# A change to a kernel

A Trainium2 kernel in raw Bass. Each change is traced through the code before it is run; then its result is given, and at the end why.

## The inputs

From the reference program:

~~~python
D_MODEL = 1024
BATCH = 1
SEQ = 512
DEPTH = 1
HEAD_DIM = 64
NORM_EPS = 1e-6
RWKV_HEADS = 8
RWKV_WIDTH = RWKV_HEADS * HEAD_DIM
LORA_DECAY = 64
LORA_AAA = 64
LORA_GATE = 128
RWKV_COLS = 3 * RWKV_WIDTH + LORA_DECAY + LORA_AAA + LORA_GATE
RWKV_SPLITS = (RWKV_WIDTH, 2 * RWKV_WIDTH, 3 * RWKV_WIDTH,
               3 * RWKV_WIDTH + LORA_DECAY, 3 * RWKV_WIDTH + LORA_DECAY + LORA_AAA)
RWKV_GN_EPS = 64e-5
CONV_WIDTH = 512
CONV_K = 3
CONV_COLS = 3 * CONV_WIDTH
ATTN_GROUPS = ((128, 1), (512, 4), (2048, 16))
HEADS_PER_GROUP = 4
ATTN_HEADS = HEADS_PER_GROUP * len(ATTN_GROUPS)
ATTN_WIDTH = ATTN_HEADS * HEAD_DIM
ATTN_COLS = 3 * ATTN_WIDTH
ATTN_OUT_WIDTH = HEADS_PER_GROUP * HEAD_DIM
ALIBI_MAX_EXP = 8.0
N_BRANCH = 3
GATE_COLS = N_BRANCH * D_MODEL
IN_COLS = RWKV_COLS + CONV_COLS + ATTN_COLS + GATE_COLS
IN_SPLITS = (RWKV_COLS, RWKV_COLS + CONV_COLS, RWKV_COLS + CONV_COLS + ATTN_COLS)
D_FF = ((8 * D_MODEL + 767) // 768) * 256
~~~

The reference program's inputs, by name, type and shape:

~~~text
x: float32 [1, 512, 1024]
norm_mix_pre: float32 [1, 1024]
norm_mix_post: float32 [1, 1024]
norm_ffn_pre: float32 [1, 1024]
norm_ffn_post: float32 [1, 1024]
w_in: float32 [1, 1024, 8704]
rwkv_mu: float32 [1, 1792]
rwkv_w0: float32 [1, 512]
rwkv_w_up: float32 [1, 64, 512]
rwkv_a0: float32 [1, 512]
rwkv_a_up: float32 [1, 64, 512]
rwkv_g_up: float32 [1, 128, 512]
rwkv_k_k: float32 [1, 512]
rwkv_k_a: float32 [1, 512]
rwkv_r_k: float32 [1, 8, 64]
rwkv_ln_w: float32 [1, 512]
rwkv_ln_b: float32 [1, 512]
conv_w: float32 [1, 3, 512]
w_branch: float32 [1, 1280, 1024]
w_out: float32 [1, 1024, 1024]
w_ffn_in: float32 [1, 1024, 5632]
w_ffn_out: float32 [1, 2816, 1024]
~~~

## The kernel

This version passes the check below. Parts that the changes do not touch are left out, as marked.

~~~python
import math
from contextlib import ExitStack
import concourse.bass as bass
from concourse import mybir
def hybrid_layer(nc, x, norm_mix_post, norm_ffn_pre, norm_ffn_post, w_in, rwkv_w_up, rwkv_a_up, rwkv_g_up,
                 rwkv_ln_w, rwkv_ln_b, w_branch, w_out, w_ffn_in, w_ffn_out, x_t, channel_params, out, spill):
    F = mybir.dt.float32
    R = mybir.dt.float32r
    I32 = mybir.dt.int32
    ALU = mybir.AluOpType
    ACT = mybir.ActivationFunctionType
    AX = mybir.AxisListType.X
    P = 128
    SEQ, D = x.shape[1], x.shape[2]
# ... lines 15 to 18 left out
    NH = RW // HD
    NJ = RW // P
    CW = 512
    CJ = CW // P
    HG, NG, NK = 4, 3, 2
    DILATION = (1, 4, 16)
    AJ = HG * NG * HD // P
# ... lines 26 to 32 left out
    CONV_T = 0
# ... lines 34 to 40 left out
    PITCH = SEQ + PAD
    LEVELS = 6
# ... lines 43 to 51 left out
    S_ATT = N_WIN + 1
    S_MERGE = [N_WIN] + [S_ATT + g for g in range(1, N_MERGE)]
    S_OUT = N_WIN + N_MERGE + 1
    S_FIN = S_OUT + N_OUT
    N_PLAIN, N_SUMMED, N_LATE_DVE = 6, 3, 2
    N_MIX = N_FIN - N_PLAIN
    S_FOUT = S_FIN + N_PLAIN
    N_SLOTS = S_FOUT + N_FOUT
    C_MU = 0
    C_W0 = C_MU + RT
    C_A0 = C_W0 + NJ
    C_KK = C_A0 + NJ
    C_KA = C_KK + NJ
    C_RK = C_KA + NJ
    C_CONV = C_RK + NJ
    C_PRE = C_CONV + 3 * CJ
    C_FPRE = C_PRE + KT
    N_PARAMS = C_FPRE + KT
    N_UNSCALED = 5
    N_WARM = 10
    PIECES = [(0, 1), (1, 2), (2, 3), (3, 4), (4, 6), (6, KT)]
    C_OMKA = 64
    C_BLOCK = 62
    S_X, S_SIGMA, S_Z, S_EPS, S_SCRAP = 0, 8, 16, 60, 56
    with ExitStack() as ctx:
        top = [(nc.sbuf_base + 127) // 128 * 128]
        def size(shape):
            return (4 * math.prod(shape[1:]) + 31) // 32 * 32
        def fixed(name, shape, dt=F):
            t = nc.alloc_sbuf_tensor_at(name, shape, dt, offset=top[0])
            top[0] += size(shape)
            return t
        w_raw = fixed("w_raw", [P, 2, SLOT])
        w_hi = fixed("w_hi", [P, 2, SLOT], R)
        w_lo = fixed("w_lo", [P, 2, SLOT], R)
        AT_A = top[0]
        a_hi = fixed("a_hi", [P, KT, SEQ], R)
        a_lo = fixed("a_lo", [P, KT, SEQ], R)
        ident = fixed("ident", [P, P])
# ... lines 91 to 97 stand in the diff
        AT_LORA = top[0]
        lora_up = fixed("lora_up", [P, RW])
        g_up_lo = nc.alloc_sbuf_tensor_at("g_up_lo", [P, RW], R, offset=top[0])
        g_up = fixed("g_up", [P, RW])
        params = fixed("params", [P, 68])
        stat = fixed("stat", [P, 64])
        small = fixed("small", [P, 128])
        RESIDUE = (nc.sbuf_base + 127) // 128 * 128 % 512
        ARENA = top[0] + (RESIDUE - top[0]) % 512
        def arena(name, shape, offset, dt=F):
            assert ARENA + offset + size(shape) <= nc.sbuf_usable_end, (name, offset)
            return nc.alloc_sbuf_tensor_at(name, shape, dt, offset=ARENA + offset), offset + size(shape)
        def up32(n):
            return (n + 31) // 32 * 32
        proj, AT_YC = arena("proj", [P, PROJ_T, PITCH], 0)
        AT_S = up32(RT * PITCH * 4)
        AT_C = up32((RT + CJ) * PITCH * 4)
        AT_Q = up32(ATT_T * PITCH * 4)
        y_c, AT_TAIL = arena("y_c", [P, 2, SEQ], AT_YC)
        causal, _ = arena("causal", [P, 2, P], AT_Q)
        wide_mask, _ = arena("wide_mask", [P, LEVELS, HD], AT_Q + 4 * 2 * P)
        x_ct, o = arena("x_ct", [P, KT, SEQ], AT_S)
        sq_x, o = arena("sq_x", [P, 2, SEQ], o)
        sq_sum, o = arena("sq_sum", [P, SEQ], o)
        rstd_x, o = arena("rstd_x", [P, SEQ], o)
        assert o <= AT_Q
        b_hi, o = arena("b_hi", [P, KT, SEQ], (AT_Q + 4 * 5 * P + 511) // 512 * 512, R)
        b_lo, o = arena("b_lo", [P, KT, SEQ], o, R)
        all_ones, o = arena("all_ones", [P, P], o)
        assert o <= AT_YC
        PITCH4 = 4 * PITCH
        bias_win, _ = arena("bias_win", [P, HG, 2 * P], AT_YC)
        bias_dil, AT_ROWS = arena("bias_dil", [P, HG, 2 * P], AT_TAIL)
        dist_i, o = arena("dist_i", [P, 2 * P], AT_ROWS, I32)
        dist_f, o = arena("dist_f", [P, 2 * P], o)
        late_f, o = arena("late_f", [P, 2 * P], o)
        mask_f, o = arena("mask_f", [P, 2 * P], o)
        step_i, o = arena("step_i", [P, P], AT_ROWS, I32)
        rem_i, o = arena("rem_i", [P, P], o, I32)
        step_f, o = arena("step_f", [P, P], o)
# ... lines 138 to 143 stand in the diff
        o_win, o = arena("o_win", [P, 2, SEQ], o)
        p_buf, o = arena("p_buf", [P, 4, 2 * SEQ], AT_C)
        assert o <= AT_Q
        yb_hi, o = arena("yb_hi", [P, CJ, SEQ], (up32((CONV_T + CJ) * PITCH4) + 511) // 512 * 512, R)
        yb_lo, _ = arena("yb_lo", [P, CJ, PITCH], CONV_T * PITCH4, R)
        pt_buf, o = arena("pt_buf", [P, 2, 2 * SEQ], o)
        ya_hi_last, o = arena("ya_hi_last", [P, 1, SEQ], o, R)
        assert o <= AT_S
        o_dil, o = arena("o_dil", [P, 2, SEQ], up32(ATT_T * PITCH4))
        assert o <= (ATT_T + 2) * PITCH4
        ya_hi_pair = nc.alloc_sbuf_tensor_at("ya_hi_pair", [P, 2, SEQ], R, offset=AT_LORA)
        ya_hi_next = nc.alloc_sbuf_tensor_at("ya_hi_next", [P, 1, SEQ], R, offset=AT_RUN)
        spill_buf, o = arena("spill_buf", [P, 2, 2, SEQ], AT_S)
        assert o <= AT_C
        mt, o = arena("mt", [P, NH, 4, HD], AT_C)
        bk_tok, o = arena("bk_tok", [P, 2, NJ, P], o)
        assert o <= AT_Q
        xm, o = arena("xm", [P, RT, P], AT_Q)
        sig, e = arena("sig", [P, 2, NJ, P], o)
        wt, _ = arena("wt", [P, NH, HD], o)
        cum, o = arena("cum", [P, NJ, P], e)
        tt, _ = arena("tt", [P, NH, HD], e)
        prev, o = arena("prev", [P, NJ, P], o)
        ep, o = arena("ep", [P, NJ, P], o)
        kk, e = arena("kk", [P, NJ, P], o)
        qb, _ = arena("qb", [P, NH, HD // 2], o)
        sq, o = arena("sq", [P, NJ, P], e)
        xs, _ = arena("xs", [P, NH, HD], e)
        gate_hi, e = arena("gate_hi", [P, P], o, R)
        gate_lo, _ = arena("gate_lo", [P, P], e, R)
        k2, e = arena("k2", [P, NJ, P], o)
        ar, o = arena("ar", [P, NJ, 2 * P], e)
        bkd, o = arena("bkd", [P, NJ, 2 * P], o)
        uv, o = arena("uv", [P, 2, NH, HD], o)
        assert o <= AT_YC, (o, AT_YC)
        sq_hi, _ = arena("sq_hi", [P, SEQ], AT_TAIL, R)
        rk, o = arena("rk", [P, NJ, P], AT_TAIL)
        state, o = arena("state", [P, NJ, 2, HD], o)
        g_tok, o = arena("g_tok", [P, NH, HD], o)
        y1, o = arena("y1", [P, NH, HD], o)
        sq_lo, _ = arena("sq_lo", [P, SEQ], o, R)
        y2, o = arena("y2", [P, NH, HD], o)
        g_up_hi, o = arena("g_up_hi", [P, RW], o, R)
        ln_wb, o = arena("ln_wb", [P, 2, RW], o)
        y_a, _ = arena("y_a", [P, NJ, SEQ], (o + 512 + 511) // 512 * 512)
        ya_lo, o = arena("ya_lo", [P, NJ, SEQ], (o + 512 + 511) // 512 * 512, R)
        yc_hi, o = arena("yc_hi", [P, 2, SEQ], (AT_C + 511) // 512 * 512, R)
        yc_lo, o = arena("yc_lo", [P, 2, SEQ], o, R)
# ... lines 192 to 195 left out
        g_ab, o = arena("g_ab", [P, 2, 2, 2, SEQ], max(o, AT_TAIL))
        assert o <= (AT_TAIL + 4 * (5 * NH * HD + NJ * P + 2 * RW) + 512 + 511) // 512 * 512
# ... lines 198 to 203 left out
        BLK, HALF = KT // 2 * P, SEQ // 2
# ... lines 205 to 207 left out
        for i in range(N_FORMS):
            t, o = arena(f"form_hi_{i}", [P, KT // 2, HALF], o, R)
            form_hi.append(t)
            t, o = arena(f"form_lo_{i}", [P, KT // 2, HALF], o, R)
            form_lo.append(t)
        AT_FORM = lambda i: 4 * FT * SEQ + i * 4 * KT * HALF
        x1, _ = arena("x1", [P, NT, D], o)
        squares, row_at = arena("squares", [P, D], AT_FORM(S3))
        row, _ = arena("row", [P, D], row_at)
        gain_ffn, _ = arena("gain_ffn", [P, D], AT_FORM(A22))
        f_hi, f_lo = [], []
        for i in range(2):
            t, o = arena(f"f_hi_{i}", [P, 2, SEQ], AT_FORM(i), R)
            f_hi.append(t)
            t, o = arena(f"f_lo_{i}", [P, 2, SEQ], o, R)
            f_lo.append(t)
        a_norm, _ = arena("a_norm", [P, KT, SEQ], 4 * SEQ * 6)
        s_raw, _ = arena("s_raw", [P, 4, KT // 2, HALF], 4 * SEQ * 14)
        f_gate = nc.alloc_sbuf_tensor_at("f_gate", [P, SEQ], F, offset=AT_RUN)
        f_silu = nc.alloc_sbuf_tensor_at("f_silu", [P, SEQ], F, offset=AT_RUN + 4 * SEQ)
        def turned_over(name, shape, offset, dt=F):
            assert offset + size(shape) <= 2 * 4 * KT * SEQ
            return nc.alloc_sbuf_tensor_at(name, shape, dt, offset=AT_A + offset), offset + size(shape)
        late_hi, o = turned_over("late_hi", [P, 2, 3 * BLK], 0, R)
        late_lo, o = turned_over("late_lo", [P, 2, 3 * BLK], o, R)
# ... lines 233 to 237 left out
        first_late_hi, _ = arena("first_late_hi", [P, 3 * BLK], 4 * SEQ * 8, R)
        first_late_lo, _ = arena("first_late_lo", [P, 3 * BLK], 4 * SEQ * 11, R)
        t12_raw = nc.alloc_sbuf_tensor_at("t12_raw", [P, 2 * BLK], F, offset=AT_RUN)
        t4_first, _ = arena("t4_first", [P, 2, BLK], 4 * SEQ * 18)
        t12_first, _ = arena("t12_first", [P, 2 * BLK], 4 * SEQ * 14)
        t12_second, _ = arena("t12_second", [P, 2 * BLK], 4 * SEQ * 16)
        x1_wide, o = arena("x1_wide", [P, NT, D], 0)
        z_gained, o = arena("z_gained", [P, 2, D], o)
        ps = ctx.enter_context(nc.psum_tensor("ps", [P, 8, SEQ], F))
# ... lines 247 to 254 left out
        hi_ready, lo_ready, slot_used = sem("hi_ready"), sem("lo_ready"), sem("slot_used")
# ... lines 256 to 285 left out
        mix_max, mix_exp, mix_den, spread = sem("mix_max"), sem("mix_exp"), sem("mix_den"), sem("spread")
# ... lines 287 to 321 left out
        plain_lo_landed = [[sem(f"plain_lo_landed_{b}_{half}") for half in range(2)] for b in range(2)]
# ... lines 323 to 360 left out
        def head_of(gi, hh, which):
            rows, j = slice(HD * (hh % 2), HD * (hh % 2) + HD), hh // 2
            return proj[rows, ATT_T + which * AJ + 2 * gi + j, PAD:PAD + SEQ]
# ... lines 364 to 389 left out
        QUARTER = P // 4
        STEP = DILATION[2] // STRIDE
        N_PAIRS = NK * HG // 2
        N_HEADS = NK * HG
        LEFT_BANK = [6] + [7] * (2 * N_LEFT - 2) + [6]
        def blocks(kind):
            if kind == 0:
                return [(n, k, 0) for n in range(NT) for k in range(max(0, n - 1), n + 1)]
            return [(r, r, 1 + g) for r in range(NT) for g in range(2)]
        def in_scores(kind, n, k, g):
            c = P * (n + k + 1) if kind == 0 else P * (2 * n + g - 1)
            return slice(c, c + P)
        ON_VECTOR = (4, 6, 7)
        def turned_blocks(u):
            return [b for b in blocks(u // HG) if u not in ON_VECTOR or b[2] == 1]
# ... lines 405 to 415 left out
        SUMS = NK * NT * HG
        assert SUMS == QUARTER
        top_of = lambda kind, t=slice(0, NT): small[:, 0:NK * NT * HG].rearrange("p (g t h) -> p g t h", g=NK, t=NT)[:, kind, t]
        sum_of = lambda kind, t=slice(0, NT): small[:, SUMS:SUMS + NK * NT * HG].rearrange("p (g t h) -> p g t h", g=NK, t=NT)[:, kind, t]
# ... lines 420 to 451 left out
            def link(self, ins):
                self.k += 1
                ins.then_inc(self.sem, 1)
                self.eng.wait_ge(self.sem, self.turn * self.per + self.base + self.k)
# ... lines 456 to 463 left out
        def _(sp):
# ... lines 465 to 540 left out
            for m in range(N_OUT):
                par.b = (S_OUT + m) % 2
                load(S_OUT + m, [(half2(par.b), wo[m])])
                if m == 0:
                    sp.wait_ge(slot_used, S_ATT + 1)
                    sp.dma_start(x_in[:], x[0].rearrange("(t p) d -> p t d", p=P)).then_inc(xin_loaded, 16)
                    sp.dma_start(gain_mix[:], norm_mix_post.broadcast_to((P, D))).then_inc(gains_loaded, 16)
                if m == 1:
                    sp.wait_ge(slot_used, S_OUT)
# ... lines 550 to 602 left out
        def _(pool):
# ... lines 604 to 606 left out
            def low(n, b):
                pool.wait_ge(hi_ready, n + 1)
                for q in range(LO_PARTS):
                    c = slice(q * SLOT // LO_PARTS, (q + 1) * SLOT // LO_PARTS)
                    g.tensor_tensor(w_lo[:, b, c], w_raw[:, b, c], w_hi[:, b, c].bitcast(F), ALU.subtract).then_inc(lo_ready, 1)
            for i, (k0, k1) in enumerate(PIECES):
# ... lines 613 to 617 left out
                g.tensor_tensor(w_lo[:, 0, c], w_raw[:, 0, c], w_hi[:, 0, c].bitcast(F),
                                ALU.subtract).then_inc(piece_lo_ready if k1 < KT else lo_ready, 1 if k1 < KT else LO_PARTS)
# ... lines 620 to 628 left out
            for quarter in range(4):
                rows = slice(quarter * P // 4, (quarter + 1) * P // 4)
                link(g.memset(params[rows, C_BLOCK + quarter % 2:C_BLOCK + quarter % 2 + 1], 1.0))
            for half in range(2):
                rows = slice(HD * half, HD * half + HD)
                link(g.memset(head_ones[rows, rows], 1.0))
# ... lines 635 to 637 left out
                                fill=0.0, base=inclusive, pattern=[[1, P]], channel_multiplier=-1))
            g.iota(dist_i[:], [[-1, 2 * P]], base=P, channel_multiplier=1).then_inc(dist_ready, 1)
            pool.wait_ge(lo_ready, lo_of(1))
            low(2, 0)
            for lv in range(LEVELS):
                b = 1 << lv
                nb = HD // b
                m = wide_mask[:, lv].rearrange("p (n b) -> p n b", b=b)
                link(g.affine_select(out=m, in_=m, compare_op=ALU.is_ge, fill=0.0, base=-b,
                                pattern=[[-2 * b, nb], [0, b]], channel_multiplier=1))
            low(3, 1)
            for lv in range(LEVELS):
                if lv == LEVELS // 2:
                    low(4, 0)
                b = 1 << lv
                nb = HD // b
                m = wide_mask[:, lv].rearrange("p (n b) -> p n b", b=b)
                link(g.affine_select(out=m, in_=m, compare_op=ALU.is_ge, fill=0.0, base=2 * b - 1,
                                pattern=[[2 * b, nb], [0, b]], channel_multiplier=-1))
            for half in range(2):
                r = slice(HD * half, HD * half + HD)
                link(g.tensor_copy(causal_chunk[r, 0::3], causal[r, 1:2, r].broadcast_to((HD, 2, HD))))
                link(g.tensor_copy(causal_chunk[r, 1:3], causal[r, 0:1, r].broadcast_to((HD, 2, HD))))
                link(g.tensor_copy(ident_pair[r], ident[r, r]))
                last = g.tensor_copy(level_mask[r], wide_mask[r, :, HD // 2 * half:HD // 2 * (half + 1)])
                if half == 0:
                    link(last)
            last.then_inc(consts_ready, 1)
            pool.wait_ge(consts_ready, 1)
            low(5, 1)
            with pool.Fori(3, S_REST // 2 + 1, 1) as i:
                for b in range(2):
                    low(i * 2 + b, b)
            pool.wait_ge(y_ready.sem, NT)
            pool.wait_ge(lo_ready, lo_of(S_REST // 2 * 2 + 1))
            for quarter in range(STEP):
                last = g.iota(step_i[QUARTER * quarter:QUARTER * (quarter + 1)], [[-1, STEP], [-STEP, QUARTER]], base=quarter,
                              channel_multiplier=STEP)
                if quarter < STEP - 1:
                    link(last)
# ... lines 678 to 684 stand in the diff
                                     pattern=[[1, 2 * P]], channel_multiplier=-HD))
                last = g.affine_select(out=rows, in_=rows, compare_op=ALU.is_ge, fill=0.0, base=HD - 1,
                                       pattern=[[-1, 2 * P]], channel_multiplier=HD)
                if kind < NK - 1:
                    link(last)
            last.then_inc(dist_ready, 1)
            pool.wait_ge(dist_ready, 3)
            with pool.Fori(S_REST // 2 + 1, (S_FIN + 1) // 2, 1) as i:
                for b in range(2):
                    low(i * 2 + b, b)
            def b_low(s):
                b = mix_buf(s)
                pool.wait_ge(b_hi_made.sem, b_hi_made.base + s + 1)
                g.tensor_tensor(w_lo[:, b, 0:2 * BLK], w_raw[:, b, 0:2 * BLK], w_hi[:, b, 0:2 * BLK].bitcast(F),
                                ALU.subtract).then_inc(b_lo_made.sem, 1)
            def t12_low(s):
                b = mix_buf(s)
                pool.wait_ge(t12_hi_made.sem, t12_hi_made.base + s + 1)
                g.tensor_tensor(w_lo[:, b, 2 * BLK:], t12_of(s)[:], w_hi[:, b, 2 * BLK:].bitcast(F),
                                ALU.subtract).then_inc(t12_lo_made.sem, 1)
            def late_low(s):
                pool.wait_ge(late_neg_made.sem, late_neg_made.base + s + 1 - N_LATE_DVE)
                pool.dma_start(late_lo[:, s % 2, 0:2 * BLK], w_raw[:, mix_buf(s), 2 * BLK:],
                               accum_op=ALU.add).then_inc(late_lo_landed[s % 2].sem, 16)
            low(S_FIN + 1, (S_FIN + 1) % 2)
            def sum_low(n):
                b = (S_FIN + n) % 2
                for half in range(2):
                    c = slice(half * SLOT // 2, (half + 1) * SLOT // 2)
                    pool.wait_ge(plain_neg.sem, plain_neg.base + 2 * (n - N_PLAIN + N_SUMMED) + half + 1)
                    pool.dma_start(w_lo[:, b, c], w_raw[:, b, c], accum_op=ALU.add).then_inc(plain_lo_landed[b][half], 16)
            low(S_FIN + 2, (S_FIN + 2) % 2)
            for n in range(N_PLAIN - N_SUMMED, N_PLAIN):
                sum_low(n)
            b_low(0)
            t12_low(0)
            b_low(1)
            t12_low(1)
            for n in range(N_MIX - 2):
                b_low(n + 2)
# ... lines 725 to 731 left out
        def _(act):
# ... lines 733 to 735 left out
            def high(n, loaded, b):
                act.wait_ge(raw_loaded[b], loaded)
                if not (isinstance(n, int) and n < 2):
                    act.wait_ge(slot_used, n - 1)
# ... lines 740 to 745 left out
            def z_root_of(t, turn, slots):
                if t < NT - 1:
                    act.wait_ge(z_tile_done, turn * (NT - 1) + t + 1)
                else:
                    act.wait_ge(slot_used, slots)
# ... lines 751 to 796 left out
            def rwkv(T):
# ... lines 798 to 802 left out
                def copy_tile(q):
# ... lines 804 to 809 left out
                    else:
                        act.wait_ge(slot_used, T * PER_T + (N_RWKV + k + 1))
# ... lines 812 to 928 left out
            def keep(i):
# ... lines 930 to 934 left out
                else:
                    act.wait_ge(slot_used, n + 1)
# ... lines 937 to 943 left out
            def exponents(u):
                kind, hh = u // HG, u % HG
                act.wait_ge(scores_max, u + 1)
                for t in range(NT):
                    c = slice(2 * P * t + (P if kind == 0 and t == 0 else 0), 2 * P * (t + 1))
                    last = s.activation(p_buf[:, u % 4, c], p_buf[:, u % 4, c], ACT.Exp, bias=less_top(u)[:, t:t + 1],
                                        accum_out=sum_of(kind, t)[:, hh:hh + 1])
# ... lines 951 to 985 left out
            s.activation(weights[0:HG], weights[0:HG], ACT.Exp).then_inc(mix_exp, 1)
            keep(4)
            half = KT // 2
            def gate_att(part):
                act.wait_ge(g_att_loaded[part], 16)
                c = slice(part * half, part * half + half)
# ... lines 992 to 1033 left out
            def plain_high_and_neg(n):
                b = (S_FIN + n) % 2
                act.wait_ge(raw_loaded[b], raw_value(S_FIN + n))
                act.wait_ge(slot_used, S_FIN + n - 1)
# ... lines 1038 to 1048 left out
            def b_high(m):
                b = mix_buf(m)
                act.wait_ge(mix_loaded[m % 2].sem, mix_loaded[m % 2].base + 32 * (m // 2 + 1))
                if m < 2:
                    act.wait_ge(slot_used, S_FOUT + m - 1)
# ... lines 1054 to 1056 left out
            def t12_high(m):
# ... lines 1058 to 1060 left out
                if m == 1:
                    act.wait_ge(slot_used, S_FOUT)
                s.copy(w_hi[:, mix_buf(m), 2 * BLK:], t12_of(m)[:]).then_inc(t12_hi_made.sem, 1)
            def late_high(m):
                b = mix_buf(m)
                act.wait_ge(t3_made.sem, t3_made.base + m + 1)
                if m == 1:
                    act.wait_ge(slot_used, S_FOUT)
# ... lines 1069 to 1073 left out
            def t4_high(m):
                act.wait_ge(t4_made.sem, t4_made.base + m + 1)
                if m == 1:
                    act.wait_ge(slot_used, S_FOUT)
# ... lines 1078 to 1087 left out
            def keep_q5(m):
                act.wait_ge(q5_done.sem, q5_done.base + m + 1)
                if m < 2:
                    act.wait_ge(slot_used, S_FOUT)
# ... lines 1092 to 1104 left out
            def f_high(m):
                act.wait_ge(f_act_ready, 2 * m + 2)
                if m >= 2:
                    act.wait_ge(slot_used, S_FOUT + m - 1)
# ... lines 1109 to 1174 left out
            for half in range(2):
# ... lines 1176 to 1178 left out
                else:
                    act.wait_ge(slot_used, N_SLOTS)
# ... lines 1181 to 1187 left out
        def _(dve):
# ... lines 1189 to 1203 left out
            for k in range(KT):
                dve.wait_ge(b_hi_ready, k + 1)
                v.scalar_tensor_tensor(out=b_lo[:, k], in0=x_ct[:, k], scalar=pre[k], in1=b_hi[:, k].bitcast(F),
                                       op0=ALU.mult, op1=ALU.subtract).then_inc(b_lo_ready, 1)
                for i, (k0, k1) in enumerate(PIECES):
                    if k == k1 - 1:
# ... lines 1210 to 1215 left out
                        v.tensor_tensor(w_lo[:, 1, c], w_raw[:, 1, c], w_hi[:, 1, c].bitcast(F),
                                        ALU.subtract).then_inc(second_lo_ready if k1 < KT else lo_ready, 1 if k1 < KT else LO_PARTS)
# ... lines 1218 to 1227 left out
            def unscaled_out(n):
                dve.wait_ge(slot_used, n + 1)
# ... lines 1230 to 1232 left out
            def low_part(i):
                dve.wait_ge(a_hi_ready, i + 1)
                k = slice(2 * i, 2 * i + 2)
                v.tensor_tensor(a_lo[:, k], x_ct[:, k], a_hi[:, k].bitcast(F), ALU.subtract).then_inc(a_lo_ready, 1)
            MIXED_AFTER = {N_RWKV - 3: (0, 2 * NJ), N_RWKV - 2: (2 * NJ, 3 * NJ), N_RWKV - 1: (3 * NJ, RT)}
            def mix_tokens(T, j0, j1):
# ... lines 1239 to 1250 left out
                for dst, (before, now) in parts:
                    last = v.tensor_tensor(dst, before, now, ALU.subtract)
# ... lines 1253 to 1257 left out
            slope = [2.0 ** (-8.0 * (a + 1) / (HG * NG)) for a in range(HG * NG)]
            def window_bias():
# ... lines 1260 to 1264 left out
                for hh in range(HG):
# ... lines 1266 to 1276 left out
            def dilated_bias():
                for gi in range(1, NG):
                    mask = ahead_f if DILATION[gi] == STRIDE else skip_f
                    for hh in range(HG):
                        last = v.scalar_tensor_tensor(out=bias_dil[:, hh, (gi - 1) * P:gi * P], in0=step_f[:],
                                                      scalar=-STRIDE * slope[gi * HG + hh], in1=mask[:],
# ... lines 1283 to 1294 left out
            for n in range(2, N_RWKV):
                if n < N_UNSCALED:
                    unscaled_out(n)
                else:
                    dve.wait_ge(slot_used, n + 1)
# ... lines 1300 to 1338 left out
            def gate_low(turn):
                dve.wait_ge(gate_then_hi.sem, gate_then_hi.at(turn, 1))
                v.tensor_tensor(gate_lo[:], xm[:, RT - 1], gate_hi[:].bitcast(F), ALU.subtract).then_inc(gate_lo_made.sem, 1)
            def rwkv(T):
# ... lines 1343 to 1350 left out
                if T == 0:
                    dve.wait_ge(ups_ready, 49)
                    v.tensor_tensor(g_up_lo[:], g_up[:], g_up_hi[:].bitcast(F), ALU.subtract).then_inc(ups_ready, 1)
# ... lines 1354 to 1364 left out
                v.tensor_tensor(sq_lo[:], sq[:].rearrange("p j t -> p (j t)"), sq_hi[:].bitcast(F),
                                ALU.subtract).then_inc(z_then_sq_lo.sem, 1)
# ... lines 1367 to 1372 left out
                v.tensor_tensor(prev[:], cum[:], sig[:, 0], ALU.subtract).then_inc(sums_run.sem, 1)
# ... lines 1374 to 1419 left out
                for a, hs, to, landed in LANDED:
                    rows = to.stop - to.start
                    last = v.tensor_tensor(tt[to, hs].rearrange("p h (blk c) -> p h blk c", blk=2),
                                           ps[landed, a, 0:2 * P].rearrange("p (h blk c) -> p h blk c", h=NH // 2, blk=2),
                                           params[to, C_BLOCK:C_BLOCK + 2].unsqueeze(1).unsqueeze(3).broadcast_to(
                                               (rows, NH // 2, 2, HD // 2)), ALU.mult)
# ... lines 1426 to 1474 left out
                for c in range(2):
                    last = v.tensor_tensor(y1[own[c]].rearrange("p (j e) v -> p j e v", e=2), y_ps[c],
                                           by_pair(small[own[c], 40:40 + NH]).unsqueeze(3).broadcast_to((HD, NJ, 2, HD)), ALU.subtract)
# ... lines 1478 to 1509 left out
            def softmax_input(p):
                kind = p // 2
                dve.wait_ge(scores_done, p + 1)
                for u in (2 * p, 2 * p + 1):
                    hh = u % HG
# ... lines 1515 to 1518 left out
                    if kind == 0:
                        v.scalar_tensor_tensor(out=pb[:, 0, P:2 * P], in0=sc[:, 0, P:2 * P], scalar=HD ** -0.5,
                                               in1=bias_win[:, hh, P:2 * P], op0=ALU.mult, op1=ALU.add)
                    t0 = 1 - kind
                    last = v.scalar_tensor_tensor(out=pb[:, t0:NT], in0=sc[:, t0:NT], scalar=HD ** -0.5,
                                                  in1=(bias_win, bias_dil)[kind][:, hh].unsqueeze(1).broadcast_to((P, NT - t0, 2 * P)),
                                                  op0=ALU.mult, op1=ALU.add)
                last.then_inc(scores_read, 1)
                dve.wait_ge(scores_read, p + 1)
                for u in (2 * p, 2 * p + 1):
                    pb = p_buf[:, u % 4].rearrange("p (n c) -> p n c", c=2 * P)
                    top = top_of(kind)[:, :, u % HG]
                    if kind == 0:
                        v.tensor_reduce(top[:, 0:1], pb[:, 0, P:2 * P], AX, ALU.max)
                    link(v.tensor_reduce(top[:, 1 - kind:NT], pb[:, 1 - kind:NT], AX, ALU.max))
                    if u >= 4:
                        dve.wait_ge(probs_ready, u - 3)
                    v.tensor_scalar(less_top(u), top, -1.0, None, ALU.mult).then_inc(scores_max, 1)
            def low_parts(t0, t1):
                for t in range(t0, t1):
                    dve.wait_ge(y_hi_ready, t + 1)
                    v.tensor_tensor(y_lo(t), y_part(t), y_hi(t).bitcast(F), ALU.subtract).then_inc(y_lo_ready, 1)
            def turn_quarters(u):
                dve.wait_ge(probs_ready, u + 1)
                dve.wait_ge(dil_turned.sem, dil_turned.base + 1)
                for quarter in range(STEP):
                    rows = slice(QUARTER * quarter, QUARTER * (quarter + 1))
                    c = slice(P + QUARTER * quarter, P + QUARTER * (quarter + 1))
                    last = v.transpose(pt_dil[rows, u % 2, :, rows],
                                       p_buf[rows, u % 4].rearrange("p (n c) -> p n c", c=2 * P)[:, :, c])
                last.then_inc(dil_turned.sem, 1)
            dve.wait_ge(y_turned.sem, y_turned.at(NT - 1))
            v.memset(pt_dil[:], 0.0).then_inc(dil_turned.sem, 1)
            dilated_distances()
            keep_values(0, 4)
            softmax_input(0)
            softmax_input(1)
            dilated_bias()
            low_parts(0, NJ)
            keep_output(0)
            keep_values(2, 4)
            softmax_input(2)
            keep_output(1)
            turn_quarters(4)
            keep_values(4, 4)
            softmax_input(3)
            keep_output(2)
            low_parts(NJ, 2 * NJ)
            turn_quarters(6)
            turn_quarters(7)
            dve.wait_ge(stats_turned, 1)
            row4, sums4 = slice(0, HG), slice(SUMS, SUMS + HG)
            top4 = top_row[row4]
            link(v.tensor_copy(top4, ps[row4, 0]))
            link(v.tensor_tensor(token_blocks(top4), token_blocks(top4), unsort(ps[row4, 1]), ALU.max))
            v.tensor_tensor(weights[row4, 0], ps[row4, 0], top4, ALU.subtract)
            v.tensor_tensor(token_blocks(weights[row4, 1]), unsort(ps[row4, 1]), token_blocks(top4),
                            ALU.subtract).then_inc(mix_max, 1)
            keep_output(3)
            dve.wait_ge(mix_exp, 1)
            v.tensor_tensor(den[row4, 0], weights[row4, 0], ps[sums4, 0], ALU.mult)
            link(v.tensor_tensor(token_blocks(den[row4, 1]), token_blocks(weights[row4, 1]), unsort(ps[sums4, 1]), ALU.mult))
# ... lines 1581 to 1587 stand in the diff
                v.tensor_tensor(y_c[:, j], o_win[:, j], ps[:, NK * j], ALU.mult)
                link(v.tensor_tensor(term, o_dil[:, j], ps[:, NK * j + 1], ALU.mult))
                v.tensor_tensor(y_c[:, j], y_c[:, j], term, ALU.add).then_inc(y_c_ready, 1)
            dve.wait_ge(y_c_ready, 2)
            low_parts(2 * NJ, BT)
            for k in range(KT):
                dve.wait_ge(g_att_ready, 1 + k // 4)
                if k < KT - 1:
                    dve.wait_ge(att_tile_done, k + 1)
                else:
                    dve.wait_ge(slot_used, S_ATT + 1)
                v.tensor_tensor(merged[:, k], ps[:, k % 4], g_att[:, k], ALU.mult).then_inc(att_merged, 1)
            dve.wait_ge(att_merged, KT)
            for g in range(N_MERGE):
                dve.wait_ge(slot_used, S_MERGE[g] + 1)
                dve.wait_ge(g_ab_ready, g + 1)
                pair = merged[:, 2 * g:2 * g + 2]
                for br in range(2):
                    b0 = merge_bank(g) + 2 * br
                    v.tensor_tensor(tmp[:], ps[:, b0:b0 + 2], g_ab[:, g % 2, br], ALU.mult).then_inc(branch_read, 1)
                    dve.wait_ge(branch_read, 2 * g + br + 1)
                    last = v.tensor_tensor(pair, pair, tmp[:], ALU.add)
                    if br == 0:
                        link(last)
                last.then_inc(pair_merged, 1)
                dve.wait_ge(merged_ready, g + 1)
                v.tensor_tensor(a_lo[:, 2 * g:2 * g + 2], pair, a_hi[:, 2 * g:2 * g + 2].bitcast(F), ALU.subtract).then_inc(a_lo_ready, 1)
            v.memset(row_ones, 1.0)
            dve.wait_ge(gains_loaded, 32)
            link(v.tensor_tensor(gain_both[:], gain_mix[:], gain_pre[:], ALU.mult))
            dve.wait_ge(xin_loaded, 16)
            for t in range(NT):
                last = v.tensor_tensor(x_gained[:, t], x_in[:, t], gain_pre[:], ALU.mult)
            link(last)
            sigma = lambda t: stat[:, S_SIGMA + t:S_SIGMA + t + 1]
            z_rstd = lambda t: stat[:, S_Z + t:S_Z + t + 1]
            x_root = lambda t: stat[:, S_X + t:S_X + t + 1]
            def z_with_gains(t):
                dve.wait_ge(z_squared, t + 1)
# ... lines 1627 to 1633 left out
            def low_turned(t):
                for half in range(2):
# ... lines 1636 to 1638 left out
                    v.tensor_tensor(a_lo[:, k, c], turned_half(t, half), a_hi[:, k, c].bitcast(F), ALU.subtract).then_inc(h_lo_ready, 1)
# ... lines 1640 to 1670 left out
            def recombined(j0, j1):
                for j in range(j0, j1):
                    k = slice(2 * j, 2 * j + 2)
                    last = v.tensor_tensor(a_norm[:, k], a_hi[:, k].bitcast(F), a_lo[:, k].bitcast(F), ALU.add)
# ... lines 1675 to 1679 left out
            def plain_act(n):
                bank = (S_FIN + n) % 2 * 2
                dve.wait_ge(slot_used, n + S_FIN + 1)
# ... lines 1683 to 1692 left out
            def form_low(f):
                dve.wait_ge(form_hi_ready.sem, form_hi_ready.base + FORM_ORDER.index(f) + 1)
                v.tensor_tensor(form_lo[f][:], form_raw(f), form_hi[f][:].bitcast(F), ALU.subtract).then_inc(form_lo_made.sem, 1)
            def mixed_forms():
                dve.wait_ge(a_normed.sem, a_normed.base + 4)
                late_1, late_2 = a_norm[:, K1, LATE], a_norm[:, K2, LATE]
                v.tensor_tensor(s_block[S1], late_1, late_2, ALU.subtract).then_inc(s_made.sem, 1)
                dve.wait_ge(s_made.sem, s_made.base + 1)
                v.tensor_tensor(s_block[S2], s_block[S1], a_block[A11], ALU.subtract).then_inc(s_made.sem, 1)
                v.tensor_tensor(s_block[S3], a_block[A11], late_1, ALU.subtract).then_inc(s_made.sem, 1)
# ... lines 1703 to 1722 left out
            def t4_low(s):
                dve.wait_ge(t4_hi_made.sem, t4_hi_made.base + s + 1)
                v.tensor_tensor(late_lo_of(s)[:, 2 * BLK:], t4_of(s), late_hi_of(s)[:, 2 * BLK:].bitcast(F),
                                ALU.subtract).then_inc(t4_lo_made.sem, 1)
            def first_late_low(s):
                dve.wait_ge(late_hi_made.sem, late_hi_made.base + s + 1)
                v.tensor_tensor(late_lo_of(s)[:, 0:2 * BLK], w_raw[:, mix_buf(s), 2 * BLK:], late_hi_of(s)[:, 0:2 * BLK].bitcast(F),
                                ALU.subtract).then_inc(late_lo_first.sem, 1)
            def less_u2(s):
                dve.wait_ge(u2_done.sem, u2_done.base + s + 1)
                dve.wait_ge(q5_kept.sem, q5_kept.base + s + 1)
                v.tensor_tensor(y_ps(s), q5_sb[:, s % 2], x_ps(s), ALU.subtract).then_inc(y_less.sem, 1)
# ... lines 1735 to 1738 left out
            def up_of_2(s):
# ... lines 1740 to 1742 left out
                v.tensor_tensor(up_2[:], q5_sb[:, s % 2], x_ps(s), ALU.subtract).then_inc(up2_made.sem, 1)
# ... lines 1744 to 1748 left out
            def f_low(m):
                dve.wait_ge(f_hi_ready, m + 1)
                v.tensor_tensor(f_lo[m % 2][:], f_all[:, 2 * m:2 * m + 2], f_hi[m % 2][:].bitcast(F),
                                ALU.subtract).then_inc(f_lo_ready, 1)
# ... lines 1753 to 1823 left out
        def _(pe):
# ... lines 1825 to 1873 left out
            for _ in range(N_WARM):
# ... lines 1875 to 1901 left out
            last.then_inc(slot_used, 1)
            late = range(PIECES[TOGETHER][0], KT)
            pe.wait_ge(lo_ready, lo_of(1))
            first_slots(1, late, range(2)).then_inc(slot_used, 1)
            pe.wait_ge(sq_added, KT - 1)
            t_.matmul(ps[:, 6], all_ones[:], sq_sum[:], start=True, stop=True).then_inc(sum_done, 1)
            for n in range(2, N_RWKV):
# ... lines 1909 to 1913 left out
                by_channel(n, n % 2, 2 * (n % 3), ahi, alo).then_inc(slot_used, 1)
            pe.wait_ge(consts_ready, 1)
            pe.wait_ge(ups_ready, 48)
            def rwkv(T):
# ... lines 1918 to 1922 left out
                def part(h, half):
                    return ps[own[lands(h, half)], h // 4, h % 4 * (HD // 2):(h % 4 + 1) * (HD // 2)]
                steps = iter(range(2 * PER_T * KT * 3))
                def fill_steps(count):
                    for _ in range(count):
# ... lines 1928 to 1939 left out
                        if kt == KT - 1 and step == 2:
                            last.then_inc(slot_used if half else first_tile, 1)
# ... lines 1942 to 1971 left out
                t_.matmul(ps[:, 3], head_ones[:].bitcast(R), sq_hi[:], start=True, stop=False)
                need(z_then_sq_lo, 1)
                t_.matmul(ps[:, 3], head_ones[:].bitcast(R), sq_lo[:], start=False, stop=True).then_inc(ssq_done.sem, 1)
# ... lines 1975 to 2012 left out
                for lv in range(1, LEVELS - 1):
                    need(excess_turned, lv - 1)
                    for h, half in FOUR_TILES:
                        last = t_.matmul(part(h, half), wt[own[half], h], qb[own[half], h], start=True, stop=True)
# ... lines 2017 to 2027 left out
                for h, half in FOUR_TILES:
                    last = t_.matmul(part(h, half), mt[own[half], h, 2 - half], tt[own[half], h, 0:HD // 2], start=True, stop=True)
# ... lines 2030 to 2093 left out
            def fill_left(count):
                for _ in range(count):
# ... lines 2096 to 2110 left out
                    if kt == KT - 1 and step == 2:
                        last.then_inc(slot_used if half else first_tile, 1)
# ... lines 2113 to 2118 left out
            def scores(p):
                kind, j = p // 2, p % 2
                if p >= 1:
                    pe.wait_ge(scores_read, p)
                for n in range(NT):
                    for gi in ((0,) if kind == 0 else (1, 2)):
                        for e in range(2):
                            q, k = head_of(gi, 2 * j + e, 0), head_of(gi, 2 * j + e, 1)
                            k0 = max(0, n - 1) if kind == 0 else n
                            c0 = 2 * P * n + (P if kind == 0 and n == 0 else 0) + (P * (gi - 1) if kind else 0)
# ... lines 2129 to 2132 left out
            def turn_probs(u):
# ... lines 2134 to 2136 left out
                for i, (n, k, g) in enumerate(turned_blocks(u)):
                    last = t_.transpose(ps[:, 4 + i // 4, i % 4 * P:(i % 4 + 1) * P],
                                        p_buf[:, u % 4, in_scores(u // HG, n, k, g)], ident[:])
# ... lines 2140 to 2144 left out
            def outputs(p):
                kind, j = p // 2, p % 2
# ... lines 2147 to 2151 left out
                if kind == 1:
                    pe.wait_ge(dil_turned.sem, dil_turned.base + 1 + sum(u < 2 * p + 2 for u in ON_VECTOR))
                bl = blocks(kind)
                for i, (n, k, g) in enumerate(bl):
                    for e in range(2):
                        rows = slice(HD * e, HD * e + HD)
                        vt = cols(ATT_T + 2 * AJ + 2 * g + j)[:, 0, k * P + HD * e:k * P + HD * e + HD]
                        last = t_.matmul(ps[rows, 6, n * P:(n + 1) * P], vt, probs_t(2 * p + e, i, n, g),
# ... lines 2160 to 2184 left out
            turn_probs(3)
            fill_left(5)
            outputs(1)
            scores(3)
            turn_values(4, 4)
            fill_left(4)
            pe.wait_ge(v_ready, 6)
            turn_probs(4)
            fill_left(5)
            turn_probs(5)
            fill_left(5)
            outputs(2)
            fill_left(6)
            turn_probs(6)
            fill_left(9)
            turn_probs(7)
            for kind in range(NK):
                for t in range(NT):
                    c = (kind * NT + t) * HG
                    last = t_.transpose(ps[0:SUMS + HG, kind, t * P:(t + 1) * P], small[:, c:c + SUMS + HG], ident[:])
            last.then_inc(stats_turned, 1)
            outputs(3)
            fill_left(33)
            def merge(g, pieces):
                b = S_MERGE[g] % 2
                wh = w_hi[:, b].rearrange("p (k c) -> p k c", k=KT)
                wl = w_lo[:, b].rearrange("p (k c) -> p k c", k=KT)
                for br, m, k in pieces:
                    if g == 0 and (br, m, k) == (1, 0, 0):
                        pe.wait_ge(spill_copied, 2 * (N_WIN - N_RWKV))
                    if k == 0 and g == 1:
                        pe.wait_ge(att_merged, KT - 3 + 2 * br + m)
                    if k == 0 and m == 0 and g >= 2:
                        pe.wait_ge(branch_read, 2 * (g - 2) + br + 1)
                    c = slice(m * P, (m + 1) * P)
                    kt = br * NJ + k
                    if m == 0 and k % 2 == 0:
                        part_ready(S_MERGE[g], kt // 2)
                    last = three(ps[:, merge_bank(g) + 2 * br + m], wh[:, kt, c], wl[:, kt, c], y_hi(kt), y_lo(kt), k == 0, k == NJ - 1)
# ... lines 2224 to 2239 stand in the diff
            pe.wait_ge(y_lo_ready, BT)
            for m in range(KT):
                c = slice(m * P, (m + 1) * P)
                if m >= 4:
                    pe.wait_ge(att_merged, m - 3)
                for k in range(2):
                    if m % 4 == 0:
                        part_ready(S_ATT, 2 * k + m // 4)
                    last = three(ps[:, m % 4], wh[:, k, c], wl[:, k, c], y_hi(2 * NJ + k), y_lo(2 * NJ + k), k == 0, k == 1)
                last.then_inc(att_tile_done if m < KT - 1 else slot_used, 1)
            for g in range(1, N_MERGE):
                merge(g, MERGE).then_inc(slot_used, 1)
            def out_unit(m, t, ks=(0, 1)):
                return by_token(S_OUT + m, (S_OUT + m) % 2, lambda k: a_hi[:, 2 * m + k], lambda k: a_lo[:, 2 * m + k],
                                m == 0, m == N_OUT - 1, t, ks, ready=t != (2 if m == 0 else 0))
            for m in range(N_OUT - 2):
                pe.wait_ge(a_lo_ready, NT + m + 1)
                for t in (2, 3, 0, 1) if m == 0 else range(NT):
                    if m == 0:
                        pe.wait_ge(branch_read, 2 * (N_MERGE - 2) + (t + 2) % NT + 1)
                    last = out_unit(m, t)
                last.then_inc(slot_used, 1)
            m = N_OUT - 1
            pe.wait_ge(a_lo_ready, NT + m)
            out_unit(m - 1, 0)
            out_unit(m - 1, 1)
            pe.wait_ge(a_lo_ready, NT + m + 1)
            out_unit(m, 0).then_inc(z_tile_done, 1)
            out_unit(m - 1, 2)
            out_unit(m, 1).then_inc(z_tile_done, 1)
            turn_wide(0)
            out_unit(m - 1, 3).then_inc(slot_used, 1)
            out_unit(m, 2, (0,))
            turn_wide(1)
            out_unit(m, 2, (1,)).then_inc(z_tile_done, 1)
            out_unit(m, 3).then_inc(slot_used, 1)
            def first_ffn(tokens, col, ks):
                b = S_FIN % 2
                wh = w_hi[:, b].rearrange("p (k c) -> p k c", k=KT)
# ... lines 2279 to 2296 left out
            first_ffn(late, 1, range(KT)).then_inc(slot_used, 1)
# ... lines 2298 to 2303 left out
            by_channel(n, par, 2 * par, a_hi, a_lo, (1,)).then_inc(slot_used, 1)
            for n in range(2, N_PLAIN):
                pe.wait_ge(f_read, n - 1)
                by_channel(n + S_FIN, (S_FIN + n) % 2, 2 * ((S_FIN + n) % 2), a_hi, a_lo,
                           summed=n if n >= N_PLAIN - N_SUMMED else None).then_inc(slot_used, 1)
# ... lines 2309 to 2390 left out
            ffn_out(0, 2, True).then_inc(slot_used, 1)
            for m in range(1, N_FOUT - 2):
# ... lines 2393 to 2395 left out
                last.then_inc(slot_used, 1)
# ... lines 2397 to 2417 left out
            last.then_inc(slot_used, 2)
# ... lines 2419 to 2421 left out
def kernel(**inputs):
# ... lines 2423 to 2430 left out
    for name in _INS:
        a = _np.ascontiguousarray(laid[name])
        arrays[name] = a
        args.append(nc.dram_tensor(name, a.shape, mybir.dt.from_np(a.dtype), kind="ExternalInput").ap())
    shape = inputs["x"].shape
    args.append(nc.dram_tensor("out", shape, mybir.dt.float32, kind="ExternalOutput").ap())
    args.append(nc.dram_tensor("spill", ((inputs["w_in"].shape[2] - inputs["rwkv_mu"].shape[1]) // 128, 128, shape[1]), mybir.dt.float32, kind="Internal").ap())
# ... lines 2438 to 2440 left out
~~~

## The check

Each version is built for the chip and then run in the instruction-level simulator with its race detector on. The run must end, and the outputs must be finite and agree with the reference within bounds. A version can fail by a data race, a semaphore race, a deadlock, NaN or inf, wrong values, a read of memory that it has not written, or a refusal by the build. The simulator fills memory that was never written with NaN and refuses most reads of bytes that still belong to an earlier tile.

## Change 1, to the kernel above

~~~diff
--- before.py
+++ after.py
@@ -91,7 +91,7 @@
         causal_chunk = fixed("causal_chunk", [P, 4, HD])
         AT_RUN = top[0]
         chunk_run = fixed("chunk_run", [P, SEQ])
-        head_rows = nc.alloc_sbuf_tensor_at("head_rows", [P, 2 * P], F, offset=top[0])
+        head_rows = nc.alloc_sbuf_tensor_at("head_rows", [P, 2 * P], R, offset=top[0])
         level_mask = fixed("level_mask", [P, LEVELS, HD // 2])
         ident_pair = fixed("ident_pair", [P, HD])
         head_ones = fixed("head_ones", [P, P])
@@ -138,6 +138,8 @@
         ahead_f, o = arena("ahead_f", [P, P], o)
         skip_f, _ = arena("skip_f", [P, P], AT_ROWS)
         weights, _ = arena("weights", [P, NK, SEQ], AT_TAIL)
+        mix_lo, _ = arena("mix_lo", [P, SEQ], AT_TAIL + 4 * SEQ, R)
+        mix_hi, _ = arena("mix_hi", [P, SEQ], AT_ROWS, R)
         top_row, o = arena("top_row", [P, SEQ], AT_ROWS)
         den, o = arena("den", [P, 2, SEQ], o)
         pt_dil, _ = arena("pt_dil", [P, 2, NT, P], o - 4 * 2 * SEQ)
@@ -678,7 +680,7 @@
             last.then_inc(dist_ready, 1)
             pool.wait_ge(dist_ready, 2)
             pool.wait_ge(y_a_ready.sem, NT)
-            link(g.memset(head_rows[:], 1.0))
+            link(g.memset(head_rows[:].bitcast(F), 1.0))
             for kind in range(NK):
                 rows = head_rows[QUARTER * kind:QUARTER * (kind + 1)]
                 link(g.affine_select(out=rows, in_=rows, compare_op=ALU.is_ge, fill=0.0, base=0,
@@ -1581,7 +1583,11 @@
             link(v.tensor_tensor(den[row4, 0], den[row4, 0], den[row4, 1], ALU.add))
             link(v.reciprocal(den[row4, 1], den[row4, 0]))
             v.tensor_tensor(weights[row4, 0], weights[row4, 0], den[row4, 1], ALU.mult)
-            v.tensor_tensor(weights[QUARTER:QUARTER + HG, 1], weights[row4, 1], den[row4, 1], ALU.mult).then_inc(mix_den, 1)
+            link(v.tensor_tensor(weights[QUARTER:QUARTER + HG, 0], weights[row4, 1], den[row4, 1], ALU.mult))
+            both = slice(0, QUARTER + HG)
+            v.tensor_copy(mix_hi[both], weights[both, 0]).then_inc(mix_den, 1)
+            dve.wait_ge(mix_den, 1)
+            v.tensor_tensor(mix_lo[both], weights[both, 0], mix_hi[both].bitcast(F), ALU.subtract).then_inc(mix_den, 1)
             for j in range(2):
                 dve.wait_ge(spread, 1 + j)
                 term = den[:, j]
@@ -2224,16 +2230,17 @@
                 return last
             MERGE = [(br, m, k) for br in range(2) for m in range(2) for k in range(NJ)]
             pe.wait_ge(y_lo_ready, 2 * NJ)
-            merge(0, MERGE[:4])
             pe.wait_ge(dist_ready, 3)
-            pe.wait_ge(mix_den, 1)
+            merge(0, MERGE[:5])
             for j in range(2):
-                for kind in range(NK):
-                    rows = slice(QUARTER * kind, QUARTER * kind + HG)
-                    last = t_.matmul(ps[:, NK * j + kind], head_rows[rows, j * P:(j + 1) * P], weights[rows, kind],
-                                     start=True, stop=True)
+                for part, mix in ((1, mix_hi), (2, mix_lo)):
+                    pe.wait_ge(mix_den, part)
+                    for kind in range(NK):
+                        rows = slice(QUARTER * kind, QUARTER * kind + HG)
+                        last = t_.matmul(ps[:, NK * j + kind], head_rows[rows, j * P:(j + 1) * P], mix[rows],
+                                         start=part == 1, stop=part == 2)
                 last.then_inc(spread, 1)
-            merge(0, MERGE[4:]).then_inc(slot_used, 1)
+            merge(0, MERGE[5:]).then_inc(slot_used, 1)
             b = S_ATT % 2
             wh = w_hi[:, b].rearrange("p (k c) -> p k c", k=2)
             wl = w_lo[:, b].rearrange("p (k c) -> p k c", k=2)
~~~

### Trace

1. Hunks in order.
   - `head_rows` changes dtype from F to R, at the same address.
   - `mix_lo` [P, SEQ] R is placed at AT_TAIL + 2048, and `mix_hi` [P, SEQ] R at AT_ROWS. Neither moves `o`.
   - The Pool memset of `head_rows` goes through `bitcast(F)`. The two affine_selects per kind now see R rows.
   - On the Vector engine the second weight row moves to `weights[32:36, 0]` and is linked. Then come `mix_hi`, a wait on `mix_den` 1, and `mix_lo`. `mix_den` now reaches 2.
   - On the PE the wait on `dist_ready` moves before the merge, and the prefix grows from 4 to 5 pieces. Each spread becomes two accumulating matmuls per kind in banks NK*j+kind.

2. Bytes. `bias_dil` takes 4*4*256 = 4096 bytes from AT_TAIL, so AT_ROWS = AT_TAIL + 4096. `weights` takes 2*512*4 = 4096 bytes, row 0 at +0 and row 1 at +2048. So `mix_lo` lies exactly on `weights[:, 1]` and `mix_hi` exactly on `top_row`. `den` starts at AT_ROWS + 2048 and is untouched by either.

3. Does `mix_hi` overwrite a live `top_row`? The last readers are the two subtractions, the second with `.then_inc(mix_max, 1)`. The Vector engine later runs `dve.wait_ge(mix_exp, 1)`, and the Exp behind that follows `mix_max`. The Vector queue is strict FIFO. `step_i` and `skip_f` at the same address were used before the top rows. `top_row` is dead by then.

4. Does `mix_lo` overwrite a live `weights[:, 1]`? Its last readers are the den product at the start and `link(v.tensor_tensor(weights[QUARTER:QUARTER + HG, 0], weights[row4, 1], ...))`. That link waits for completion, and `dve.wait_ge(mix_den, 1)` follows. The PE no longer reads `weights` at all. The overlap is ordered.

5. Same-engine read after write. The Trainium skill's page on VectorE says the DRAIN does not make this safe without a wait. `weights[row4, 0]` is written with no increment, then rows 32 to 35 are written with a link. The link's increment belongs to a later instruction on the in-order engine, so its arrival covers both writes before `tensor_copy(mix_hi[both], weights[both, 0])`. `mix_lo` reads `mix_hi` after the wait on `mix_den` 1. Both hazards close.

6. Are the gap rows read unwritten? `both` is slice(0, 36), while the weights fill only rows 0..3 and 32..35. For rows 4..31, the bytes AT_TAIL..+2048 are `bias_dil` for hh 0 and 1. `dilated_bias` writes `bias_dil[:, hh, (gi - 1) * P:gi * P]` for gi 1 and 2, that is columns 0..127 and 128..255 on all partitions. They are therefore written. Their mask values come from lines left out. An infinite mask would make inf - inf in `mix_lo` rows 4..31, but the matmuls take only `rows` 0..3 and 32..35. Those values have already been added to scores, so a sane finite mask is most plausible.

7. Semaphore `mix_den`. Increment 1 comes from the copy and increment 2 from the subtraction, which sits behind the Vector engine's own wait on 1. The PE waits 1 then 2 for j = 0. For j = 1 both waits are already met. Each threshold has one possible increment. The extra link raises the chain's own `self.k` and its target together, so its later waits shift consistently. Another engine using a fixed number on that chain is not visible.

8. Deadlock from moving `pe.wait_ge(dist_ready, 3)`. Formerly four merge pieces stood before it. They carry no `then_inc`, since `slot_used` is raised only after the remaining pieces. Nothing could have depended on them, so the wait moved up cannot form a new cycle. The Pool's third increment needs `y_a_ready` and earlier lows, none of which is raised by these pieces.

9. The fifth piece. With NJ = 4, MERGE[4] is (0, 1, 0), going to bank merge_bank(0)+1. `merge_bank` is left out, but the spreads take banks 0..3 and a merge group needs four banks, so 4..7 fits, which gives bank 5. Its last transposes are from `turn_probs(5)`, with 8 blocks. Units 6 and 7 turn only g = 1, four blocks, in bank 4. `outputs(2)` consumed unit 5 long before, and `keep_output(3)` concerns bank 6, which outputs(3) writes. The weights for kt 0 were covered by `part_ready` at m = 0, k = 0, and `y_lo_ready` was waited at 2*NJ = 8. The group opened in bank 5 stays open across the spreads. These write other banks, and `MERGE[5:]` starts at k = 1 without start. Accumulation survives.

10. Spread accumulation. For j = 0: part 1 writes bank 0 from rows 0..3 and bank 1 from rows 32..35, with start true. Part 2 adds into the same banks with start false. For j = 1 the banks are 2 and 3. The PSUM page says `first_mm` clears only its own bank's bits, so kinds do not disturb one another. Each bank sees one row tile within the group. `last` is part 2, kind 1, and matmuls complete in program order, so `spread` covers all four. The stats in banks 0 and 1 were read by the Vector engine before `mix_den` 1.

11. Values. `head_rows` holds 0 and 1, exact in R. `mix_hi` is the rounded weight and `mix_lo` the remainder, so their sum keeps nearly fp32 accuracy. Shapes: stationary [4, 128], moving [4, 512], one bank of output, both operands R and starting on the same partition.

12. Operand legality. The Vector engine writes R elsewhere, as in `a_lo`, with R inputs bitcast to F, and the new subtraction does the same. The Pool affine_select now has R for both `in_` and `out`. Could the builder refuse it? The memset avoids R on purpose, yet the select does not. The Trainium skill does not say. A K = 4 R matmul at partition 32 is likewise not forbidden by anything stated.

13. Later users of the region. `g_ab` sits at max(o, AT_TAIL), and its loads are in lines left out. `mix_hi` extends the life of AT_ROWS until `spread` 2. `den` beside it is already live until `y_c_ready` 2, later than that, so a load of a range reaching `den` would have had to wait longer. A load touching only the `top_row` part cannot be excluded.

14. Weighing. No printed line gives a certain fault. The residual risks are a refusal of the R affine_select and a hidden load over `mix_hi`. The riskiest new access is the `mix_lo` write over `weights[:, 1]`, closed by the link on the row 32 product. The forecast is a pass.

Verdict before the run: it passes the check (chance of passing: 73 in 100).

### Result

The version read memory that it had not written, or went out of bounds.

~~~text
RuntimeError: Attempt to read data for sbuf tensor weights_89 (id: 46) accessed memory that's potentially conflicting with
  - bias_dil_79 (line 109, 
~~~

## Trying a fix

The message reports a read through `weights_89` (id 46) of bytes that still conflict with `bias_dil_79`. Line 109 follows the latter's name; it is the allocating return inside `arena`, and the text is cut after it. Both tensors start at AT_TAIL. `dilated_bias` writes `bias_dil` on all partitions, and `weights` later takes over only rows 0 to 3 and 32 to 35 of column block 0. The change's `both = slice(0, QUARTER + HG)` makes `v.tensor_copy(mix_hi[both], weights[both, 0])` read rows 0 to 35, so rows 4 to 31 belong to the earlier tensor. Step 6 saw those rows but accepted them as written. The `mix_lo` subtraction repeats the slip. A repair must confine both operations to the two row groups that the matmuls read. Filling the gap would serve no reader.

~~~diff
--- before.py
+++ after.py
@@ -1585,8 +1585,12 @@
             v.tensor_tensor(weights[row4, 0], weights[row4, 0], den[row4, 1], ALU.mult)
             link(v.tensor_tensor(weights[QUARTER:QUARTER + HG, 0], weights[row4, 1], den[row4, 1], ALU.mult))
-            both = slice(0, QUARTER + HG)
-            v.tensor_copy(mix_hi[both], weights[both, 0]).then_inc(mix_den, 1)
+            mix_rows = [slice(QUARTER * kind, QUARTER * kind + HG) for kind in range(NK)]
+            for rows in mix_rows:
+                last = v.tensor_copy(mix_hi[rows], weights[rows, 0])
+            last.then_inc(mix_den, 1)
             dve.wait_ge(mix_den, 1)
-            v.tensor_tensor(mix_lo[both], weights[both, 0], mix_hi[both].bitcast(F), ALU.subtract).then_inc(mix_den, 1)
+            for rows in mix_rows:
+                last = v.tensor_tensor(mix_lo[rows], weights[rows, 0], mix_hi[rows].bitcast(F), ALU.subtract)
+            last.then_inc(mix_den, 1)
             for j in range(2):
                 dve.wait_ge(spread, 1 + j)
~~~

Every read of `weights`, `mix_hi` and `mix_lo` now covers only rows 0 to 3 or 32 to 35, which their own writers filled. Each pair of Vector instructions raises `mix_den` once, on its last member, so the totals stay 1 and 2 and in-order completion covers the first member. No space is added. What remains is a fault hidden behind the first: bank 5 for the fifth piece, or a left-out load over `mix_hi`. A pass is likelier. Chance of passing: 84 in 100.

The patched version passed the check.

The run confirms that reading only rows 0..3 and 32..35 removes the refused read, and that the rest of the change passes (not run on a chip). The patch cures the fault and gives up nothing of the change but two single spanning instructions, each now two. "A repair must confine both operations" is too strong: writing rows 4..31 under `weights` before the copy would also satisfy the rule. No printed line shows another place to mend.

## Why change 1 failed

The check's own rule decides: most reads of bytes that still belong to an earlier tile are refused, whether or not the bytes hold finite values, and this copy's read is one of them. Before the change nothing read across the gap, since the PE took `weights[rows, kind]` in four written rows of each kind.

A chip would likely compute the right result. The VectorE page makes each partition lane independent, so stale rows reach only rows 4..31 of `mix_hi` and `mix_lo`, which no matmul takes.

The trace in hindsight. Step 6 went wrong. It found the exact bytes, then closed with "They are therefore written" and turned to whether the mask could be infinite. It assumed that a write under any name satisfies the check. The `arena` lines of `bias_dil` and `weights` at AT_TAIL show two names on one range, and no printed write to `weights` covers the gap.

Step 14 consequently said that no printed line gives a certain fault, and ranked the wrong access as riskiest: the `mix_lo` write over `weights[:, 1]` is ordered, whereas the copy's source was the refused read. The fear in steps 12 and 14 of a refusal of the R affine_select falls too, as does that of a harmful load over `mix_hi` so far as the check can show: the patched version leaves both as they were, and it built and passed.

To carry over. When a change merges several small row-range accesses into one spanning slice over an aliased buffer, list the rows in the gaps and find who wrote each under the name being read. Most reads of stale finite bytes from an earlier tensor fail this check even when no later result uses them.
